# A change to a kernel

A Trainium2 kernel in raw Bass. Each change is traced through the code before it is run; then its result is given, and at the end why.

## The inputs

From the reference program:

~~~python
D_MODEL = 2048
BATCH = 1
SEQ = 512
DEPTH = 1
RNN_WIDTH = D_MODEL // 2
RNN_BLOCKS = 16
RNN_BLOCK_DIM = RNN_WIDTH // RNN_BLOCKS
CONV_WIDTH = 4
LRU_C = 8.0
N_HEADS = 8
HEAD_DIM = 128
ATTN_WIDTH = N_HEADS * HEAD_DIM
IDX_HEADS = 16
IDX_DIM = 64
INDEX_TOPK_MAX = 256
Q_BLOCK = 64
D_FF = 4 * D_MODEL
NORM_EPS = 1e-6
SPLITS = (RNN_WIDTH, RNN_WIDTH, ATTN_WIDTH, ATTN_WIDTH, ATTN_WIDTH,
          IDX_HEADS * IDX_DIM, IDX_DIM, IDX_HEADS, D_MODEL, D_MODEL)
D_IN = sum(SPLITS)
SPLIT_OFFSETS = tuple(int(o) for o in np.cumsum(SPLITS)[:-1])
kernel_name = 'hybrid_rglru_dsa_gated_block'
_drawn_inputs = setup_inputs
def setup_inputs(seed: int = 0) -> dict:
    key = jax.random.key(seed)
    ks = jax.random.split(key, 20)
    f32 = jnp.float32
    def nrm(k, shape, fan_in):
        return jax.random.normal(k, shape, f32) * (fan_in ** -0.5)
    x = jax.random.normal(ks[0], (BATCH, SEQ, D_MODEL), f32)
    norm_mix_g = 1.0 + 0.02 * jax.random.normal(ks[1], (DEPTH, D_MODEL), f32)
    w_in = nrm(ks[2], (DEPTH, D_MODEL, D_IN), D_MODEL)
    conv_w = nrm(ks[3], (DEPTH, CONV_WIDTH, RNN_WIDTH), CONV_WIDTH)
    conv_b = 0.02 * jax.random.normal(ks[4], (DEPTH, RNN_WIDTH), f32)
    w_rg_r = nrm(ks[5], (DEPTH, RNN_BLOCKS, RNN_BLOCK_DIM, RNN_BLOCK_DIM), RNN_BLOCK_DIM)
    b_rg_r = 0.02 * jax.random.normal(ks[6], (DEPTH, RNN_WIDTH), f32)
    w_rg_i = nrm(ks[7], (DEPTH, RNN_BLOCKS, RNN_BLOCK_DIM, RNN_BLOCK_DIM), RNN_BLOCK_DIM)
    b_rg_i = 0.02 * jax.random.normal(ks[8], (DEPTH, RNN_WIDTH), f32)
    u = jax.random.uniform(ks[9], (DEPTH, RNN_WIDTH), f32, 0.9, 0.999)
    a0 = u ** (1.0 / LRU_C)
    lru_lambda = jnp.log(a0) - jnp.log1p(-a0)
    w_branch_rnn = nrm(ks[10], (DEPTH, RNN_WIDTH, D_MODEL), RNN_WIDTH)
    w_branch_attn = nrm(ks[11], (DEPTH, ATTN_WIDTH, D_MODEL), ATTN_WIDTH)
    w_out = nrm(ks[12], (DEPTH, D_MODEL, D_MODEL), D_MODEL)
    norm_mlp_g = 1.0 + 0.02 * jax.random.normal(ks[13], (DEPTH, D_MODEL), f32)
    w_mlp_up = nrm(ks[14], (DEPTH, D_MODEL, D_FF), D_MODEL)
    w_mlp_down = nrm(ks[15], (DEPTH, D_FF, D_MODEL), D_FF)
    norm_final_g = 1.0 + 0.02 * jax.random.normal(ks[16], (D_MODEL,), f32)
    return {'x': x, 'norm_mix_g': norm_mix_g, 'w_in': w_in, 'conv_w': conv_w,
            'conv_b': conv_b, 'w_rg_r': w_rg_r, 'b_rg_r': b_rg_r, 'w_rg_i': w_rg_i,
            'b_rg_i': b_rg_i, 'lru_lambda': lru_lambda, 'w_branch_rnn': w_branch_rnn,
            'w_branch_attn': w_branch_attn, 'w_out': w_out, 'norm_mlp_g': norm_mlp_g,
            'w_mlp_up': w_mlp_up, 'w_mlp_down': w_mlp_down, 'norm_final_g': norm_final_g}
def setup_inputs(seed=0):
    import zlib
    import numpy as np
    out = dict(_drawn_inputs(seed))
    spreads = {}
    factors = {'b_rg_r': 48.384, 'b_rg_i': 36.994, 'norm_mlp_g': 3.154, 'norm_final_g': 8.465}
    for name, (base, spread) in spreads.items():
        noise = np.random.default_rng([zlib.crc32(name.encode()), seed]).standard_normal(out[name].shape)
        drawn = base * np.exp(spread * noise) if base else spread * noise
        out[name] = __import__('jax').numpy.asarray(drawn.astype(out[name].dtype))
    for name, factor in factors.items():
        out[name] = (out[name] * factor).astype(out[name].dtype)
    return out
~~~

## The kernel

This version passes the check below. Parts that the changes do not touch are left out, as marked.

~~~python
import numpy as np
import concourse.bass as bass
from concourse import mybir
F32 = mybir.dt.float32
F32R = mybir.dt.float32r
ACT = mybir.ActivationFunctionType
ALU = mybir.AluOpType
AX = mybir.AxisListType
P = 128
S = 512
D = 2048
RNN = D // 2
HEADS = 8
HD = 128
# ... lines 15 to 20 left out
TT = S // P
KD = D // P
# ... lines 23 to 30 left out
IKW = IDX_DIM + IDX_HEADS
# ... lines 32 to 41 left out
KP = KD // 2
# ... lines 43 to 58 left out
HALVES = [slice(0, IDX_DIM), slice(IDX_DIM, 2 * IDX_DIM)]
CHUNK_W = [P * (t + 1) for t in range(TT)]
CHUNK_O = [sum(CHUNK_W[:t]) for t in range(TT)]
PACKED = sum(CHUNK_W)
# ... lines 63 to 70 left out
class Semaphores:
    def __init__(self, nc):
# ... lines 73 to 123 left out
        self.lru_v = nc.alloc_semaphore("lru_v")
        self.lru_a = nc.alloc_semaphore("lru_a")
        self.scores_ready = nc.alloc_semaphore("scores_ready")
        self.biased = nc.alloc_semaphore("biased")
        self.negmax = nc.alloc_semaphore("negmax")
        self.exped = nc.alloc_semaphore("exped")
# ... lines 130 to 135 stand in the diff
        self.yb_hi = nc.alloc_semaphore("yb_hi")
        self.yb_lo = nc.alloc_semaphore("yb_lo")
        self.mix_ok = nc.alloc_semaphore("mix_ok")
        self.mix_hi = nc.alloc_semaphore("mix_hi")
        self.mix_lo = nc.alloc_semaphore("mix_lo")
        self.h_sp = nc.alloc_semaphore("h_sp")
# ... lines 142 to 183 left out
def hybrid_block(nc, x, g_mix, w_in, conv_w, conv_b, w_r, b_r, w_i, b_i, lam, w_br, w_ba, w_out,
# ... lines 185 to 187 left out
    def at(name, kb, shape, dt):
        return nc.alloc_sbuf_tensor_at(name, shape, dt, offset=BASE + int(kb * KB))
# ... lines 190 to 196 left out
    R3, R4 = 112, 144
# ... lines 198 to 201 left out
    score = at("score", R3 + 20, [P, PACKED - P], F32)
    work = at("work", R3 + 24.5, [P, PACKED - P], F32)
    dist = at("dist", R3 + 29, [P, S], F32)
    mix = at("mix", R3, [P, KD, S], F32)
    junk1 = at("junk1", R4, [P, D], F32)
    diag = at("diag", R4 + 16.125, [P, TT, P], F32)
    ones = at("ones", R4 + 18.125, [P, P], F32)
    rbuf = at("rbuf", R4 + 33, [P, 4, S], F32)
    ikw = at("ikw", R4 + 41, [P, S], F32)
    ikd = at("ikd", R4 + 43, [P, S], F32)
    rx = at("rx", R4, [P, KR, RXW], F32)
    yahi = at("yahi", R4, [P, KR, RXW], F32R)
    rg = at("rg", R4 + 16.125, [P, KR, S], F32)
    yalo = at("yalo", R4 + 16.125, [P, KR, S], F32R)
    lru = {n: at(f"lru_{n}", R4 + 32.125 + 4 * k, [P, 2, S], F32)
           for k, n in enumerate(["xc", "rr", "ii", "aa", "th"])}
    xclo = at("xclo", R4 + 48.125, [P, 2, S], F32R)
    bdhi = at("bdhi", R3 + 28, [P, 2, 2, P], F32R)
    bdlo = at("bdlo", R3 + 30, [P, 2, 2, P], F32R)
    yb = at("yb", R4, [P, KR, S], F32)
    khi = at("khi", R4 + 16, [P, 2, S], F32R)
    klo = at("klo", R4 + 20, [P, 2, S], F32R)
    qhi = at("qhi", R4 + 24, [P, 2, S], F32R)
# ... lines 225 to 232 stand in the diff
    h = at("h", R4, [P, TT, D], F32)
    sqjunk = at("sqjunk", 140, [P, S], F32)
    ga_tmp = at("ga_tmp", R4 + 56, [P, 2, S], F32)
    HALF = S // 2
    hs = [at(f"hs{k}", 190 + 7 * k, [P, 7, HALF], F32) for k in range(2)]
    sum_at = {0: 112, 1: 126, 2: 176, 3: 48, 4: 80, 7: 32}
# ... lines 239 to 276 left out
    par_rows = at("par_rows", R4 + 54.5, [PR_ROWS, P], F32)
    bd = at("bd", R4 + 52.5, [P, 2, 2, P], F32)
# ... lines 279 to 282 left out
    abias = at("abias", top - 5.0, [P, PACKED], F32)
# ... lines 284 to 293 left out
    stream = [nc.alloc_psum_tensor(f"stream{b}", [P, S], F32) for b in range(4)]
    aux = [nc.alloc_psum_tensor(f"aux{b}", [P, S], F32) for b in range(4)]
    bank = stream + aux
    turned = bank[1:7]
# ... lines 298 to 323 left out
    def up_bank(u, j):
        return bank[4 * (u % 2) + "ABC".index(AT[j])]
    def halves(b):
        return b[:].rearrange("p (c n) -> p c n", c=2)
    def dn_buf(g, n):
        return 0 if isinstance(g, int) and g == 0 else 1 - n
    def dn_landed(g, n):
        if isinstance(g, int) and g == 0:
# ... lines 332 to 338 left out
    def dn_bank(n, j, r):
        return bank[4 * n + r] if AT[j] == "A" else bank[(2 if AT[j] == "B" else 3) + 4 * r]
# ... lines 341 to 345 left out
    def _(sp):
        def load(n, slot, dst, src):
            if not isinstance(n, int) or n >= 2:
                sp.wait_ge(s.lo_ready, n - 1)
            sp.dma_start(dst, src).then_inc(raw_in[slot], 16)
        def blocks(n, cols, src, k0=0, units=4, j0=0):
            for j in range(j0, units):
                load(n + j, (U_IQRX + j) % 2, four(raw[(U_IQRX + j) % 2]),
                     src[:, k0 + 4 * j:k0 + 4 * j + 4, cols])
# ... lines 355 to 362 left out
        blocks(U_IQRX, bass.ds(C_IQ, 512), w_in_k, units=1)
# ... lines 364 to 385 left out
        def up_load(i, u, first):
# ... lines 387 to 389 left out
            elif u == 0:
                sp.wait_ge(s.lo_ready, U_ML - 1)
                sp.dma_start(up_b[k][:], w_up_k[:, 1, :, bass.ds(256 * i, 256)]).then_inc(s.up_b[k], 16)
                sp.wait_ge(s.lo_ready, U_ML)
                sp.dma_start(up_a[k][:], w_up_k[:, 0, :, bass.ds(256 * i, 256)]).then_inc(s.up_a[k], 16)
# ... lines 395 to 399 left out
            sp.dma_start(up_a[k][:], w_up_k[:, 0, :, bass.ds(256 * i, 256)]).then_inc(s.up_a[k], 16)
            sp.dma_start(up_b[k][:], w_up_k[:, 1, :, bass.ds(256 * i, 256)]).then_inc(s.up_b[k], 16)
# ... lines 402 to 417 left out
        def dn_load(dst, sem, st, half, c):
            sp.dma_start(dst[:], w_down_k[:, half, bass.ds(4 * (st[0]), 4), dn_cols(st[1], c)]).then_inc(sem, 16)
# ... lines 420 to 427 left out
        def load_sums(g, q):
            sp.dma_start(dsum[q][:].bitcast(F32).rearrange("p c i n -> p (c i n)"),
                         sums_d[bass.ds(g, 1), q].rearrange("a p c i n -> (a p) (c i n)")).then_inc(s.dn_s[q], 16)
# ... lines 431 to 451 left out
        def dn_loads(g, n, more, first=False):
# ... lines 453 to 477 left out
        def dn_group(g, more, first=False):
# ... lines 479 to 494 left out
    def _(pool):
# ... lines 496 to 551 left out
        def hid_sums(i, a21):
            pool.wait_ge(s.up_sq, 2 * i + 4)
            pool.tensor_tensor(hraw[:, S1], a21[:], hraw[:, A22], ALU.subtract).then_inc(s.hs_add, 1)
            pool.tensor_tensor(hraw[:, S3], hraw[:, A11], a21[:], ALU.subtract).then_inc(s.hs_add, 1)
            pool.wait_ge(s.hs_add, 4 * i + 1)
            pool.tensor_tensor(hraw[:, S2], hraw[:, S1], hraw[:, A11], ALU.subtract).then_inc(s.hs_add, 1)
# ... lines 558 to 608 left out
    def _(act):
        act.dma_start(par_rows[PR_GMIX:PR_GMIX + 16, :],
                      g_mix[0].rearrange("(c p) -> c p", p=P)).then_inc(s.gmix_in, 16)
        for row, src, n in ((PR_GMLP, g_mlp[0], 16), (PR_CB, conv_b[0], 8),
                            (PR_BR, b_r[0], 8), (PR_BI, b_i[0], 8), (PR_LAM, lam[0], 8)):
            act.dma_start(par_rows[row:row + n, :], src.rearrange("(c p) -> c p", p=P)).then_inc(s.par_in, 16)
        act.dma_start(par_rows[PR_CW:PR_CW + 32, :],
                      conv_w[0].rearrange("j (c p) -> (j c) p", p=P)).then_inc(s.par_in, 16)
        def hi(n, slot, landed, width=2048):
# ... lines 618 to 620 left out
            nc.scalar.copy(whi[slot][:, 0:width], raw[slot][:, 0:width]).then_inc(s.hi_ready, 1)
# ... lines 622 to 627 left out
        nc.scalar.copy(par[:, 0:KD], bank[0][:, 0:KD]).then_inc(s.par_ok, 1)
        act.wait_ge(s.par_ok, 1)
        for c in range(KD):
            if c == 1:
                act.wait_ge(s.ikw_in, 16)
                nc.scalar.copy(whi[0][:, 0:KP * IKW], raw[0][:, 0:KP * IKW]).then_inc(s.ikw_hi, 1)
            if c == 8:
                act.wait_ge(raw_in[0], 16)
                nc.scalar.copy(whi[0][:, KP * IKW:KD * IKW], raw[0][:, KP * IKW:KD * IKW]).then_inc(s.hi_ready, 1)
                act.wait_ge(s.par_t, 2)
                nc.scalar.copy(par[:, KD:PR_ROWS], bank[0][:, KD:PR_ROWS]).then_inc(s.par_ok, 1)
# ... lines 639 to 653 left out
        def keys():
            act.wait_ge(s.rsb_t, 1)
            nc.scalar.copy(rs_b[:], aux[1][:]).then_inc(s.rsb_ok, 1)
            act.wait_ge(s.drained, 1)
            act.dma_start(ikd[IDX_DIM:2 * IDX_DIM, :], ikw[0:IDX_DIM, :]).then_inc(s.ikd_in, 16)
            nc.scalar.copy(ikhi[0:IDX_DIM, :], ikw[0:IDX_DIM, :]).then_inc(s.ik_hi, 1)
        def keys_again():
# ... lines 661 to 663 left out
            nc.scalar.copy(ikhi[IDX_DIM:P, :], ikd[IDX_DIM:P, :]).then_inc(s.ik_hi, 1)
# ... lines 665 to 680 left out
        for i in range(2):
            for j in range(8):
# ... lines 683 to 686 left out
                for q in range(4):
                    if j == 3:
                        act.wait_ge(s.quarter, 4 * (U_IQRX + 3) + q + 1 + 32 * i)
                        for e in range(2):
                            nc.scalar.copy(iq[HALVES[e], q, e, P:S], stream[q][HALVES[e], P:S]).then_inc(s.iq_hi, 1)
# ... lines 692 to 697 left out
        for i in range(2):
# ... lines 699 to 702 left out
            for q in range(4):
                act.wait_ge(s.quarter, 4 * (U_RG + 3) + q + 1 + 16 * i)
                nc.scalar.copy(rg[:, 4 * i + q], stream[q][:]).then_inc(s.drained, 1)
# ... lines 706 to 712 left out
        for i in range(4):
# ... lines 714 to 718 left out
            nc.scalar.copy(bdhi[:], bd[:]).then_inc(s.lru_hi, 1)
            for j in range(2):
                act.wait_ge(s.lru_v, lru_dve(i, "conv3", j))
                nc.scalar.copy(yahi[:, 2 * i + j, 0:S], lru["xc"][:, j]).then_inc(s.lru_hi, 1)
            for j in range(2):
                act.wait_ge(s.lru_mm, 2 * i + j + 1)
                nc.scalar.activation(lru["rr"][:, j], aux[2 * j][:], ACT.Sigmoid, bias=par[:, bass.ds(PR_BR + 2 * i + j, 1)]).then_inc(s.lru_a, 1)
            for j in range(2):
                nc.scalar.activation(lru["ii"][:, j], aux[2 * j + 1][:], ACT.Sigmoid, bias=par[:, bass.ds(PR_BI + 2 * i + j, 1)]).then_inc(s.lru_a, 1)
            for j in range(2):
                act.wait_ge(s.lru_a, lru_act(i, "r", j))
                nc.scalar.activation(lru["aa"][:, j], lru["rr"][:, j], ACT.Exp, scale=nsp8[:, bass.ds(2 * i + j, 1)]).then_inc(s.lru_a, 1)
            for j in range(2):
                nc.scalar.activation(lru["th"][:, j], lru["rr"][:, j], ACT.Tanh, scale=sp8[:, bass.ds(2 * i + j, 1)]).then_inc(s.lru_a, 1)
# ... lines 733 to 736 left out
            for j in range(2):
                act.wait_ge(s.lru_v, lru_dve(i, "y", j))
                nc.scalar.copy(yahi[:, bass.ds(2 * i + j, 1), 0:S].rearrange("p a n -> p (a n)"), lru["xc"][:, j]).then_inc(s.lru_a, 1)
            next_hi(U_GA, 4, i, 3)
            for q in range(4):
                act.wait_ge(s.quarter, 4 * (U_GA + 3) + q + 1 + 16 * i)
                nc.scalar.copy(mix[:, 4 * i + q], stream[q][:]).then_inc(s.drained, 1)
# ... lines 744 to 748 left out
        def exp_of(H, j):
            act.wait_ge(s.negmax, 4 * H + 4)
            for t in range(TT):
                o = CHUNK_O[t]
                v = sm[:, j, o:o + CHUNK_W[t]]
                nc.scalar.activation(v, v, ACT.Exp, bias=smneg[:, 4 * j + t:4 * j + t + 1],
                                     accum_out=smsum[:, 4 * j + t:4 * j + t + 1]).then_inc(s.exped, 1)
        def pt_copy(H, banks=(2, 3, 4)):
# ... lines 757 to 762 stand in the diff
            nc.scalar.copy(dst, bank[5 + j][:]).then_inc(s.yb_done, 1)
        def head_hi(p, j, dst, scale):
# ... lines 765 to 771 stand in the diff
                exp_of(2 * (p - 1), 0)
                exp_of(2 * (p - 1) + 1, 1)
# ... lines 774 to 783 stand in the diff
                yb_copy(p - 1, 1)
        for i in range(2):
# ... lines 786 to 802 stand in the diff
                yb_copy(3, 1)
                act.wait_ge(s.yb_done, HEADS)
                for c in range(KR):
                    nc.scalar.copy(ybhi[:, c], yb[:, c]).then_inc(s.yb_hi, 1)
            next_hi(U_GB, 6, i, 3)
            for q in range(4):
                act.wait_ge(s.drained, B_GB + q + 1 + 8 * i)
                nc.scalar.activation(gb[:, q], gb[:, q], ACT.Sigmoid).then_inc(s.gb_sig, 1)
            next_hi(U_GB, 6, i, 4)
            if last:
                for c in range(KD - 4):
                    act.wait_ge(s.mix_ok, c + 1)
                    nc.scalar.copy(mhi[:, c], mix[:, c]).then_inc(s.mix_hi, 1)
            next_hi(U_GB, 6, i, 5)
        gate_b(0, True, False)
        with act.Fori(1, 3) as i:
            gate_b(i, False, False)
        gate_b(3, False, True)
        for c in range(KD - 4, KD):
            act.wait_ge(s.mix_ok, c + 1)
            nc.scalar.copy(mhi[:, c], mix[:, c]).then_inc(s.mix_hi, 1)
        def sum_raw(k):
# ... lines 825 to 828 left out
            for q, src, c in ((A11, x1[:, 0:HALF], 0), (A22, x2[:, HALF:S], 1), (A12, x2[:, 0:HALF], 1)):
                nc.scalar.activation(hs[k % 2][:, q], src, ACT.Copy,
                                     scale=par[:, PR_GMLP + 2 * k + c:PR_GMLP + 2 * k + c + 1]).then_inc(s.st_raw, 1)
        def sum_hi(k):
            act.wait_ge(s.st_add, 4 * k + 4)
            nc.scalar.copy(shi[k], hs[k % 2][:]).then_inc(s.st_hi, 1)
        def sum_hi_parts(k, parts, adds):
            act.wait_ge(s.st_add, adds)
            nc.scalar.copy(shi[k][:, parts], hs[k % 2][:, parts]).then_inc(s.st_hi, 1)
        def squares(c, tiles=(0, 1, 2, 3), done=0):
            for e, t in enumerate(tiles):
# ... lines 840 to 846 left out
        for i in range(4):
            for j in range(4):
# ... lines 849 to 852 left out
                if i == 3 and j == 2:
                    act.wait_ge(s.quarter, 4 * U_ML - 4)
                    act.wait_ge(s.up_a[0], 16)
                    nc.scalar.copy(uwhi[0][:], up_parts(0)[4][0]).then_inc(s.up_hi, 1)
# ... lines 857 to 865 left out
        def up_act(g, u, first):
# ... lines 867 to 871 left out
            for j in range(4 if first else 0, 7):
                act.wait_ge(s.up_mm, n + j + 1)
                if j == 1 and not first:
                    act.wait_ge(s.up_c, 3 * i)
                    nc.scalar.copy(snap["U3"][:], a_old).then_inc(s.up_snap, 1)
                if j == 3 and not first:
                    nc.scalar.activation(c21[:], a_old, ACT.Relu).then_inc(s.up_snap, 1)
                if j == 4 and not first:
                    act.wait_ge(s.up_c, 3 * i + 1)
                    nc.scalar.copy(snap["P1"][:], a).then_inc(s.up_snap, 1)
                if j == 5:
                    act.wait_ge(s.up_c, 3 * i + 3)
                    nc.scalar.copy(state_q[:], c).then_inc(s.up_snap, 1)
                if j == 6:
                    act.wait_ge(s.up_c, 3 * i + 2)
                    nc.scalar.copy(snap["U2"][:], a).then_inc(s.up_snap, 1)
# ... lines 888 to 893 left out
                nc.scalar.copy(uwhi[(7 * u + j) % 4][:], parts[j]).then_inc(s.up_hi, 1)
# ... lines 895 to 901 left out
        def hid_relu(g, u):
            i = 4 * g + u - 1
            begun = not isinstance(i, int) or i >= 1
# ... lines 905 to 909 left out
            a21 = h21_last if isinstance(i, int) and i == PAIRS - 1 else h21
            nc.scalar.activation(a21[:], c21[:], ACT.Square).then_inc(s.up_sq, 1)
        def hid_square(g, u):
            i = 4 * g + u - 1
            begun = not isinstance(i, int) or i >= 1
# ... lines 915 to 918 left out
        def hid_hi(g, u):
            i = 4 * g + u - 1
            act.wait_ge(s.hs_add, 4 * i + 4)
            if not isinstance(i, int) or i >= 1:
                act.wait_ge(s.hs_sph[u % 2], 32 * g + 16 * ((u - 2) // 2 + 1))
            nc.scalar.copy(hhi[:], hraw[:]).then_inc(s.hs_hi, 1)
        def first_part(j):
            nc.scalar.copy(uwhi[j][:], up_parts(0)[4][j]).then_inc(s.up_hi, 1)
# ... lines 927 to 941 left out
        nc.scalar.copy(snap["P1"][:], up_bank(0, 0)[:, 0:HALF]).then_inc(s.up_snap, 1)
# ... lines 943 to 965 left out
        def dn_act(g, n, first, last, begins=False):
            st = 2 * g + n
            for m in range(14):
# ... lines 969 to 973 left out
                if first and m == 1:
                    act.wait_ge(s.up_c, 3 * PAIRS)
                    nc.scalar.copy(snap["U3"][:], up_bank(3, 0)[:, 0:HALF]).then_inc(s.up_snap, 1)
# ... lines 977 to 1001 left out
                nc.scalar.copy(dhi[m % 7][:], parts[j]).then_inc(s.dn_hi, 1)
# ... lines 1003 to 1055 left out
    def _(dve):
        V = nc.vector
        def lo(n, slot, width=2048):
            dve.wait_ge(s.hi_ready, n + 1)
            V.tensor_tensor(wlo[slot][:, 0:width], raw[slot][:, 0:width], whi[slot][:, 0:width].bitcast(F32),
                            ALU.subtract).then_inc(s.lo_ready, 1)
# ... lines 1062 to 1065 left out
        for c in range(KD):
            if c == 1:
                dve.wait_ge(s.ikw_hi, 1)
                V.tensor_tensor(wlo[0][:, 0:KP * IKW], raw[0][:, 0:KP * IKW], whi[0][:, 0:KP * IKW].bitcast(F32),
                                ALU.subtract).then_inc(s.ikw_lo, 1)
            if c == 8:
                dve.wait_ge(s.hi_ready, 1)
                V.tensor_tensor(wlo[0][:, KP * IKW:KD * IKW], raw[0][:, KP * IKW:KD * IKW],
                                whi[0][:, KP * IKW:KD * IKW].bitcast(F32), ALU.subtract).then_inc(s.lo_ready, 1)
# ... lines 1075 to 1077 left out
            V.scalar_tensor_tensor(out=ulo[:, c], in0=turned[c % 6][:], scalar=par[:, PR_GMIX + c:PR_GMIX + c + 1],
                                   in1=uhi[:, c].bitcast(F32), op0=ALU.mult, op1=ALU.subtract).then_inc(s.feat_lo, 1)
# ... lines 1080 to 1090 left out
        def lam_op(ins):
            n_lam[0] += 1
            ins.then_inc(s.lam_step, 1)
# ... lines 1094 to 1117 left out
        def keys_lo():
            for k, src in enumerate((ikw, ikd)):
                half = slice(IDX_DIM * k, IDX_DIM * k + IDX_DIM)
                dve.wait_ge(s.ik_hi, k + 1)
                V.tensor_tensor(iklo[half, :], src[half, :], ikhi[half, :].bitcast(F32),
                                ALU.subtract).then_inc(s.ik_lo, 1)
# ... lines 1124 to 1136 left out
        for i in range(2):
            for j in range(8):
# ... lines 1139 to 1144 left out
                if j == 3:
                    for q in range(4):
                        for e in range(2):
                            dve.wait_ge(s.iq_hi, 8 * i + 2 * q + e + 1)
                            ins = V.tensor_tensor(iq[HALVES[1 - e], q, e, P:S], stream[q][HALVES[e], P:S],
                                                  iq[HALVES[e], q, e, P:S].bitcast(F32), ALU.subtract)
                        ins.then_inc(s.drained, 1)
# ... lines 1152 to 1158 left out
        def tk(ins):
            step[0] += 1
            ins.then_inc(s.topk_step, 1)
# ... lines 1162 to 1183 left out
        def one(t, i, j, a=0, b=S):
            return t[:, bass.ds(2 * i + j, 1), a:b].rearrange("p a n -> p (a n)")
        with dve.Fori(0, 4) as i:
            next_lo(U_GA, 4, i, 0)
            for j in range(2):
                V.tensor_scalar(xc[:, j], one(rx, i, j, PAD - 3, RXW - 3), par[:, bass.ds(PR_CW + 2 * i + j, 1)],
                                par[:, bass.ds(PR_CB + 2 * i + j, 1)], ALU.mult, ALU.add).then_inc(s.lru_v, 1)
            for k in range(1, 4):
                for j in range(2):
                    dve.wait_ge(s.lru_v, lru_dve(i, f"conv{k - 1}", j))
                    V.scalar_tensor_tensor(out=xc[:, j], in0=one(rx, i, j, PAD - 3 + k, RXW - 3 + k),
                                           scalar=par[:, bass.ds(PR_CW + 8 * k + 2 * i + j, 1)], in1=xc[:, j],
# ... lines 1196 to 1198 left out
            V.tensor_tensor(bdlo[:], bd[:], bdhi[:].bitcast(F32), ALU.subtract).then_inc(s.lru_lo, 1)
            for j in range(2):
                dve.wait_ge(s.lru_hi, 3 * i + j + 2)
                V.tensor_tensor(xclo[:, j], xc[:, j], one(yahi, i, j).bitcast(F32), ALU.subtract).then_inc(s.lru_lo, 1)
# ... lines 1203 to 1222 left out
            for j in range(2):
                dve.wait_ge(s.lru_a, lru_act(i, "hi", j))
                V.tensor_tensor(one(yalo, i, j), xc[:, j], one(yahi, i, j).bitcast(F32), ALU.subtract).then_inc(s.lru_v, 1)
            dve.wait_ge(s.lru_v, lru_dve(i, "lo", 1))
            next_lo(U_GA, 4, i, 3)
        with dve.Fori(0, 4) as i:
# ... lines 1229 to 1231 left out
            for q in range(4):
                m = mix[:, bass.ds(4 * i + q, 1)].rearrange("p a n -> p (a n)")
# ... lines 1234 to 1236 left out
        def soft(H, j):
            dve.wait_ge(s.scores_ready, H + 1)
            for t in range(TT):
                b, c = place[t]
                o, n = CHUNK_O[t], CHUNK_W[t]
                V.scalar_tensor_tensor(out=sm[:, j, o:o + n], in0=abias[:, o:o + n],
                                       scalar=slopes[:, bass.ds(H, 1)], in1=bank[b + 3 * j][:, c:c + n],
                                       op0=ALU.mult, op1=ALU.add).then_inc(s.biased, 1)
            for t in range(TT):
                o, n = CHUNK_O[t], CHUNK_W[t]
                dve.wait_ge(s.biased, 4 * H + t + 1)
                V.tensor_reduce(smneg[:, 4 * j + t:4 * j + t + 1], sm[:, j, o:o + n], AX.X, ALU.max,
                                negate=True).then_inc(s.negmax, 1)
        def quotient(H, j):
            dve.wait_ge(s.exped, 4 * H + 4)
            V.reciprocal(sminv[:, 4 * j:4 * j + 4], smsum[:, 4 * j:4 * j + 4]).then_inc(s.recip, 1)
            dve.wait_ge(s.recip, H + 1)
# ... lines 1254 to 1257 left out
        def kq_parts(p, j, first, hi_t, lo_t, scale, again=True):
            for m in range(2):
                dve.wait_ge(s.quarter, 4 * (U_KQ + j) + 2 * m + 2 + 16 * p)
                if again:
                    dve.wait_ge(s.kq_lo, 4 * p + first + m - 1)
                V.tensor_tensor(vf[:, m], stream[m][:], rs_b[:], ALU.mult).then_inc(s.drained, 1)
            for m in range(2):
                dve.wait_ge(s.kq_hi, first + m + 1 + 4 * p)
# ... lines 1266 to 1271 stand in the diff
            if lag:
                soft(2 * (p - 1), 0)
                soft(2 * (p - 1) + 1, 1)
                quotient(2 * (p - 1), 0)
            kq_parts(p, 1, 0, khi, klo, 1.0, lag)
# ... lines 1277 to 1283 stand in the diff
                next_lo(U_HD, 4, i, j)
            for t in range(TT):
                dve.wait_ge(s.quarter, 4 * (U_HD + 3 + 4 * i) + t + 1)
                V.tensor_scalar(vv[:, 4 * i:4 * i + 4, t], stream[t][:].rearrange("p (e d) -> p e d", e=4),
                                rs1[:, t:t + 1], None, ALU.mult).then_inc(s.drained, 1)
        heads(0, False)
        with dve.Fori(1, 4) as p:
            heads(p, True)
        def gate_b(i, first, last):
            if first:
                soft(6, 0)
                soft(7, 1)
            for j in range(3):
                next_lo(U_GB, 6, i, j)
# ... lines 1298 to 1303 stand in the diff
                    dve.wait_ge(s.yb_hi, c + 1)
                    V.tensor_tensor(yblo[:, c], yb[:, c], ybhi[:, c].bitcast(F32), ALU.subtract).then_inc(s.yb_lo, 1)
            next_lo(U_GB, 6, i, 3)
            dve.wait_ge(s.drained, B_GB + 8 * i)
            for q in range(4):
                dve.wait_ge(s.quarter, 4 * (U_GB + 3) + q + 1 + 24 * i)
                V.tensor_tensor(gb[:, q], stream[q][:], rs_b[:], ALU.mult).then_inc(s.drained, 1)
            next_lo(U_GB, 6, i, 4)
            if last:
                for c in range(KD - 4):
                    dve.wait_ge(s.mix_hi, c + 1)
                    V.tensor_tensor(mlo[:, c], mix[:, c], mhi[:, c].bitcast(F32), ALU.subtract).then_inc(s.mix_lo, 1)
            next_lo(U_GB, 6, i, 5)
            for q in range(4):
                m = mix[:, 4 * i + q] if isinstance(i, int) else \
                    mix[:, bass.ds(4 * i + q, 1)].rearrange("p a n -> p (a n)")
# ... lines 1320 to 1327 left out
        with dve.Fori(1, 3) as i:
            gate_b(i, False, False)
        gate_b(3, False, True)
        for c in range(KD - 4, KD):
            dve.wait_ge(s.mix_hi, c + 1)
            V.tensor_tensor(mlo[:, c], mix[:, c], mhi[:, c].bitcast(F32), ALU.subtract).then_inc(s.mix_lo, 1)
        def sum_adds(k):
# ... lines 1335 to 1338 left out
            V.scalar_tensor_tensor(out=v[:, S1], in0=x1[:, HALF:S], scalar=g, in1=v[:, A22], op0=ALU.mult,
                                   op1=ALU.subtract).then_inc(s.st_add, 1)
            V.scalar_tensor_tensor(out=v[:, S3], in0=x1[:, HALF:S], scalar=g, in1=v[:, A11], op0=ALU.mult,
                                   op1=ALU.subtract, reverse1=True).then_inc(s.st_add, 1)
            dve.wait_ge(s.st_add, 4 * k + 1)
            V.tensor_tensor(v[:, S2], v[:, S1], v[:, A11], ALU.subtract).then_inc(s.st_add, 1)
            dve.wait_ge(s.st_add, 4 * k + 3)
            V.tensor_tensor(v[:, S4], v[:, S2], v[:, A12], ALU.add).then_inc(s.st_add, 1)
        def sum_lo(k):
            dve.wait_ge(s.st_hi, k + 1)
            V.tensor_tensor(slo[k], hs[k % 2][:], shi[k].bitcast(F32), ALU.subtract).then_inc(s.st_lo, 1)
        def first_add(dst, x, y):
            V.tensor_tensor(dst, x, y, ALU.add).then_inc(s.up_add, 1)
        def first_lo(j):
            dve.wait_ge(s.up_hi, j + 1)
            V.tensor_tensor(uwlo[j][:], up_parts(0)[4][j], uwhi[j][:].bitcast(F32), ALU.subtract).then_inc(s.up_lo, 1)
# ... lines 1355 to 1389 left out
        def up_dve(g, u, first):
# ... lines 1391 to 1398 left out
            for j in range(3 if first else 0, 7):
                if j in (0, 2) and not first:
                    hid_out(i - 1, u - 1, j)
                if j == 0:
                    dve.wait_ge(s.up_a[u % 2], loaded)
                    if not isinstance(n, int) or n:
# ... lines 1405 to 1417 left out
                V.tensor_tensor(uwlo[k][:], parts[j], uwhi[k][:].bitcast(F32), ALU.subtract).then_inc(s.up_lo, 1)
                if j == 0 and (not isinstance(i, int) or i >= 2):
                    hid_lo(i - 2)
        def hid_out(i, u, j):
            dve.wait_ge(s.up_mm, 7 * i + 8 + j)
            dve.wait_ge(s.up_snap, 5 * i + {0: 1, 2: 4}[j])
            if j == 0:
                dve.wait_ge(s.up_sq, 2 * i + 2)
                if isinstance(i, int) and i == 0:
                    dve.wait_ge(s.ss2_ok, 16)
            parts = [(up_bank(u, 3), 0, snap["P1"], ALU.add)] if j == 0 else \
                [(up_bank(u, 5), 1, snap["U2"], ALU.subtract), (None, 2, snap["U3"], ALU.subtract)]
# ... lines 1430 to 1436 left out
        def hid_lo(i):
            dve.wait_ge(s.hs_hi, i + 1)
            V.tensor_tensor(hlo[:], hraw[:], hhi[:].bitcast(F32), ALU.subtract).then_inc(s.hs_lo, 1)
        def last_add(k, dst, raws, adds=None):
# ... lines 1441 to 1446 left out
            if dst == S1:
                ins = V.scalar_tensor_tensor(out=v[:, S1], in0=x1[:, HALF:S], scalar=g, in1=v[:, A22],
                                             op0=ALU.mult, op1=ALU.subtract)
            elif dst == S3:
                ins = V.scalar_tensor_tensor(out=v[:, S3], in0=x1[:, HALF:S], scalar=g, in1=v[:, A11],
                                             op0=ALU.mult, op1=ALU.subtract, reverse1=True)
            elif dst == S2:
                ins = V.tensor_tensor(v[:, S2], v[:, S1], v[:, A11], ALU.subtract)
            else:
                ins = V.tensor_tensor(v[:, S4], v[:, S2], v[:, A12], ALU.add)
            ins.then_inc(s.st_add, 1)
        def last_lo(k, parts, count):
            dve.wait_ge(s.st_hi, count)
            V.tensor_tensor(slo[k][:, parts], hs[k % 2][:, parts], shi[k][:, parts].bitcast(F32),
                            ALU.subtract).then_inc(s.st_lo, 1)
# ... lines 1462 to 1499 left out
        def dn_dve(g, n, first, begins=False):
            st = 2 * g + n
            for m in range(14):
# ... lines 1503 to 1569 left out
                V.tensor_tensor(dlo[m % 7][:], parts[j], dhi[m % 7][:].bitcast(F32), ALU.subtract).then_inc(s.dn_lo, 1)
# ... lines 1571 to 1622 left out
    def _(pe):
        T = nc.tensor
# ... lines 1625 to 1627 left out
        def products(dst, pairs, first, last):
            n = len(pairs)
            for k, (ah, al, bh, bl) in enumerate(pairs):
                T.matmul(dst, ah, bh, start=first and k == 0, stop=False)
                T.matmul(dst, ah, bl, start=False, stop=False)
                ins = T.matmul(dst, al, bh, start=False, stop=last and k == n - 1)
            return ins
        def all_four(d):
            return [d - 4 + m + 1 for m in range(4)]
        def feature_unit(n, slot, hi_t, lo_t, k0, first, last, free, t0=0):
# ... lines 1638 to 1655 left out
        def feature_block(base, i, per, off, units, hi_t, lo_t, free, after=(), t0=0):
# ... lines 1657 to 1662 left out
        def turn_last():
            pe.wait_ge(s.st_raw, 3 * 6)
            pe.wait_ge(s.st_add, 4 * 6 - 2)
            for t in range(TT):
                pe.wait_ge(s.drained, B_WO + 4 * 3 + t + 1)
                for k in (6, 7):
                    for c in range(2):
                        ins = T.transpose(aux[2 * (k % 2) + c][:, P * t:P * t + P],
                                          h[:, t, P * (2 * k + c):P * (2 * k + c) + P], ident[:])
                    if t == TT - 1:
                        ins.then_inc(s.st_t, 1)
        def turn_h(k):
# ... lines 1675 to 1678 left out
            for c in range(2):
                for t in range(TT):
                    ins = T.transpose(aux[2 * (k % 2) + c][:, P * t:P * t + P],
                                      h[:, t, P * (2 * k + c):P * (2 * k + c) + P], ident[:])
            ins.then_inc(s.st_t, 1)
# ... lines 1684 to 1688 left out
        def turn_x(c):
# ... lines 1690 to 1692 left out
            for t in range(TT):
                ins = T.transpose(turned[c % 6][:, P * t:P * t + P], xt[:, t, P * c:P * c + P], ident[:])
            ins.then_inc(s.feat_t, 1)
        for _ in range(12):
            T.transpose(bank[7][:, 0:P], ident[:], ident[:])
        pe.wait_ge(s.gmix_in, 16)
        T.transpose(bank[0][:, 0:KD], par_rows[0:KD, :], ident[0:KD, 0:KD]).then_inc(s.par_t, 1)
        for _ in range(10):
            T.transpose(bank[7][:, 0:P], ident[:], ident[:])
        def index_key(c):
# ... lines 1703 to 1707 left out
            ins = products(aux[3][0:IKW, :], [(wh[:, c], wl[:, c], u_hi[c], u_lo[c])], c == 0, c == KD - 1)
            if c % 4 == 3:
                ins.then_inc(s.quarter, 1)
        for c in range(4):
            turn_x(c)
        for keys, tiles in (((0, 1), (4, 5)), ((2,), (6, 7)), ((3, 4), (8, 9)), ((5, 6), (10, 11)),
# ... lines 1714 to 1718 left out
            if tiles == (6, 7):
                pe.wait_ge(s.par_in, 16 * 6)
                pe.wait_ge(s.par_ok, 1)
                T.transpose(bank[0][:, 0:PR_ROWS], par_rows[:], ident[0:PR_ROWS, 0:PR_ROWS]).then_inc(s.par_t, 1)
        def spread_rs():
            pe.wait_ge(s.zeros_ok, 4)
            pe.wait_ge(s.diag_ok, TT)
            for t in range(TT):
                ins = T.matmul(aux[1][:, P * t:P * t + P], ones[:], diag[:, t], start=True, stop=True)
            ins.then_inc(s.rsb_t, 1)
        def turn_iw():
            pe.wait_ge(s.drained, 1)
            for t in range(1, TT):
                ins = T.transpose(aux[0][:, IKW * (t - 1):IKW * t], ikw[0:IKW, P * t:P * t + P], ident[0:IKW, 0:IKW])
            ins.then_inc(s.iwt, 1)
        def idx_step(i, st):
            j, t = st // 3, 1 + st % 3
            for hh in range(2):
# ... lines 1737 to 1739 left out
                T.matmul(aux[b][:, 0:n], iq[:, j, hh, c], ikhi[:, 0:n], start=True, stop=False)
                T.matmul(aux[b][:, 0:n], iq[:, j, hh, c], iklo[:, 0:n], start=False, stop=True).then_inc(s.idx_mm, 1)
# ... lines 1742 to 1756 left out
        with loop(0, 4) as i:
            def lru_gates():
                for j in range(2):
                    pe.wait_ge(s.lru_lo, 3 * i + j + 2)
                    xh, xl = yahi[:, bass.ds(2 * i + j, 1), 0:S].rearrange("p a n -> p (a n)"), xclo[:, j]
                    for gate in range(2):
                        bh, bl = bdhi[:, j, gate], bdlo[:, j, gate]
                        ins = products(aux[2 * j + gate][:], [(bh, bl, xh, xl)], True, True)
                    ins.then_inc(s.lru_mm, 1)
# ... lines 1766 to 1770 left out
        def pair_unit(n, slot, half, free):
            pe.wait_ge(s.lo_ready, n + 1)
            wh, wl = eight(whi[slot]), eight(wlo[slot])
            for m in range(2):
# ... lines 1775 to 1777 left out
                for k0 in (0, 4):
                    products(stream[m][:], [(wh[:, k, c], wl[:, k, c], u_hi[8 * half + k], u_lo[8 * half + k])
# ... lines 1780 to 1782 left out
        def head_scores(p, first=False):
            for j in range(2):
# ... lines 1785 to 1787 left out
                for t in (3, 2, 0, 1):
                    b, c = place[t]
                    n = CHUNK_W[t]
                    qs = slice(P * t, P * t + P)
                    ins = products(bank[b + 3 * j][:, c:c + n],
                                   [(qhi[:, j, qs], qlo[:, j, qs], khi[:, j, 0:n], klo[:, j, 0:n])], True, True)
                ins.then_inc(s.scores_ready, 1)
# ... lines 1795 to 1801 stand in the diff
                    pe.wait_ge(s.yb_done, HEADS - 1)
                for t in range(kc, TT):
                    o = CHUNK_O[t] + P * kc
# ... lines 1805 to 1815 stand in the diff
            d = B_KQ + 4 * p
            pair_unit(n, U_KQ % 2, 0, d - 2 if lag else d - 4)
            if lag:
                head_scores(p - 1, first)
            pair_unit(n + 1, (U_KQ + 1) % 2, 1, 0)
            if lag:
                turn_p(2 * (p - 1), 0)
            pair_unit(n + 2, U_KQ % 2, 0, d)
            if lag:
                values(2 * (p - 1), 0)
                turn_p(2 * (p - 1) + 1, 1)
            pair_unit(n + 3, (U_KQ + 1) % 2, 1, 0)
            if lag:
                values(2 * (p - 1) + 1, 1)
# ... lines 1830 to 1832 left out
        heads(0, False)
        heads(1, True, True)
        heads(2, True)
        heads(3, True)
        head_scores(3)
        def gate_b(i, first):
# ... lines 1839 to 1846 left out
            if first:
                for j, after in enumerate((after0, after1, after2, lambda: None)):
# ... lines 1849 to 1872 left out
        def up_pe(i, u, first):
# ... lines 1874 to 1877 left out
            for j, q0, q1 in steps:
# ... lines 1879 to 1889 left out
                for q in range(q0, q1):
                    wh, wl, sh, sl = uwhi[k][:, q], uwlo[k][:, q], shi[q][:, j], slo[q][:, j]
                    if AT[j] != "A":
                        if q:
                            T.matmul(dst, wl, sh, start=False, stop=False, skip_group_check=True)
                        ins = T.matmul(both(q), wh, both_parts(q, j), start=opens and q == 0, stop=q == KP - 1,
                                       skip_group_check=True)
                        if q == 0:
                            T.matmul(dst, wl, sh, start=False, stop=False, skip_group_check=True)
                        continue
                    T.matmul(dst, wh, sh, start=opens and q == 0, stop=False, skip_group_check=not opens)
                    T.matmul(dst, wh, sl, start=False, stop=False, skip_group_check=not opens)
                    ins = T.matmul(dst, wl, sh, start=False, stop=q == KP - 1, skip_group_check=not opens)
                if q1 == KP:
                    ins.then_inc(s.up_mm, 1)
# ... lines 1905 to 1909 left out
        def dn_rows(n, j, r, halves_of):
# ... lines 1911 to 1913 left out
            for hf in halves_of:
                for q in range(2):
# ... lines 1916 to 1918 left out
                    T.matmul(dst, sh, wh, start=opens and i == 0, stop=False, skip_group_check=not opens)
                    T.matmul(dst, sh, wl, start=False, stop=False, skip_group_check=not opens)
                    ins = T.matmul(dst, sl, wh, start=False, stop=i == 3, skip_group_check=not opens)
            return ins
        def dn_pe(g, n, last):
            st = 2 * g + n
            for m in range(10 if last else 14):
# ... lines 1926 to 1937 left out
                for r in range(2):
                    ins = dn_rows(n, j, r, (hf,))
                ins.then_inc(s.dn_mm, 1)
# ... lines 1941 to 1972 left out
~~~

## The check

Each version is built for the chip and then run in the instruction-level simulator with its race detector on. The run must end, and the outputs must be finite and agree with the reference within bounds. A version can fail by a data race, a semaphore race, a deadlock, NaN or inf, wrong values, a read of memory that it has not written, or a refusal by the build. The simulator fills memory that was never written with NaN and refuses most reads of bytes that still belong to an earlier tile.

## Change 1, to the kernel above

~~~diff
--- before.py
+++ after.py
@@ -130,6 +130,9 @@
         self.recip = nc.alloc_semaphore("recip")
         self.normed = nc.alloc_semaphore("normed")
         self.p_t = nc.alloc_semaphore("p_t")
+        self.vt_hi = nc.alloc_semaphore("vt_hi")
+        self.vt_lo = nc.alloc_semaphore("vt_lo")
+        self.pt_lo = nc.alloc_semaphore("pt_lo")
         self.pt_done = nc.alloc_semaphore("pt_done")
         self.av_ready = nc.alloc_semaphore("av_ready")
         self.yb_done = nc.alloc_semaphore("yb_done")
@@ -225,8 +228,11 @@
     qlo = at("qlo", R4 + 28, [P, 2, S], F32R)
     vf = at("vf", R4 + 32, [P, 2, S], F32)
     vv = at("vv", R4, [P, HEADS, TT, HD], F32)
+    vhi = at("vhi", R4 + 36, [P, TT, HD], F32R)
+    vlo = at("vlo", R4 + 38, [P, TT, HD], F32R)
     sm = at("sm", R4 + 40, [P, 2, PACKED], F32)
-    pt = at("pt", R4 + 50, [P, PACKED], F32)
+    pt = at("pt", R4 + 50, [P, PACKED], F32R)
+    ptlo = at("ptlo", R4 + 55, [P, PACKED], F32R)
     ybhi = at("ybhi", R4 + 16, [P, KR, S], F32R)
     yblo = at("yblo", R4 + 32, [P, KR, S], F32R)
     gb = at("gb", R4 + 48, [P, 4, S], F32)
@@ -757,6 +763,11 @@
             for b, (o, n) in enumerate(((0, 512), (512, 512), (1024, 256))):
                 act.wait_ge(s.p_t, H + 1)
                 nc.scalar.copy(pt[:, o:o + n], bank[banks[b]][:, 0:n]).then_inc(s.pt_done, 1)
+        def v_hi(H, first=False):
+            if not first:
+                act.wait_ge(s.av_ready, H)
+            src = vv[:, H] if isinstance(H, int) else vv[:, bass.ds(H, 1)].rearrange("p a t d -> p (a t) d")
+            nc.scalar.copy(vhi[:], src).then_inc(s.vt_hi, 1)
         def yb_copy(p, j):
             act.wait_ge(s.av_ready, 2 * p + j + 1)
             dst = yb[:, 2 * p + j] if isinstance(p, int) else yb[:, bass.ds(2 * p + j, 1)].rearrange("p a n -> p (a n)")
@@ -765,7 +776,7 @@
             for m in range(2):
                 act.wait_ge(s.drained, B_KQ + j + m + 4 * p)
                 nc.scalar.activation(dst[:, m], vf[:, m], ACT.Copy, scale=scale).then_inc(s.kq_hi, 1)
-        def heads(p, lag):
+        def heads(p, lag, first=False):
             next_hi(U_KQ, 4, p, 0)
             next_hi(U_KQ, 4, p, 1)
             if lag:
@@ -774,10 +785,12 @@
             head_hi(p, 1, khi, 1.0)
             next_hi(U_KQ, 4, p, 2)
             if lag:
+                v_hi(2 * (p - 1), first)
                 pt_copy(2 * (p - 1))
             next_hi(U_KQ, 4, p, 3)
             if lag:
                 yb_copy(p - 1, 0)
+                v_hi(2 * (p - 1) + 1)
                 pt_copy(2 * (p - 1) + 1)
             head_hi(p, 3, qhi, HD ** -0.5)
             if lag:
@@ -786,17 +799,20 @@
             for j in range(4):
                 next_hi(U_HD, 4, i, j)
         heads(0, False)
-        with act.Fori(1, 4) as p:
+        heads(1, True, True)
+        with act.Fori(2, 4) as p:
             heads(p, True)
         def gate_b(i, first, last):
             next_hi(U_GB, 6, i, 0)
             if first:
                 exp_of(6, 0)
                 exp_of(7, 1)
+                v_hi(6)
                 pt_copy(6, (4, 7, 6))
             next_hi(U_GB, 6, i, 1)
             if first:
                 yb_copy(3, 0)
+                v_hi(7)
                 pt_copy(7, (4, 7, 5))
             next_hi(U_GB, 6, i, 2)
             if first:
@@ -1266,6 +1282,15 @@
                 V.scalar_tensor_tensor(out=lo_t[:, m], in0=vf[:, m], scalar=scale,
                                        in1=hi_t[:, m].bitcast(F32), op0=ALU.mult,
                                        op1=ALU.subtract).then_inc(s.kq_lo, 1)
+        def v_rest(H):
+            dve.wait_ge(s.vt_hi, H + 1)
+            src = vv[:, H] if isinstance(H, int) else vv[:, bass.ds(H, 1)].rearrange("p a t d -> p (a t) d")
+            V.tensor_tensor(vlo[:], src, vhi[:].bitcast(F32), ALU.subtract).then_inc(s.vt_lo, 1)
+        def pt_rest(H, banks=(2, 3, 4)):
+            for b, (o, n) in enumerate(((0, 512), (512, 512), (1024, 256))):
+                dve.wait_ge(s.pt_done, 3 * H + b + 1)
+                V.tensor_tensor(ptlo[:, o:o + n], bank[banks[b]][:, 0:n], pt[:, o:o + n].bitcast(F32),
+                                ALU.subtract).then_inc(s.pt_lo, 1)
         def heads(p, lag):
             next_lo(U_KQ, 4, p, 0)
             next_lo(U_KQ, 4, p, 1)
@@ -1277,7 +1302,13 @@
             if lag:
                 quotient(2 * (p - 1) + 1, 1)
             next_lo(U_KQ, 4, p, 2)
+            if lag:
+                v_rest(2 * (p - 1))
+                pt_rest(2 * (p - 1))
             next_lo(U_KQ, 4, p, 3)
+            if lag:
+                v_rest(2 * (p - 1) + 1)
+                pt_rest(2 * (p - 1) + 1)
             kq_parts(p, 3, 2, qhi, qlo, HD ** -0.5)
         for i in range(2):
             for j in range(4):
@@ -1298,6 +1329,11 @@
                 if first and j == 0:
                     quotient(6, 0)
                     quotient(7, 1)
+                    v_rest(6)
+                    pt_rest(6, (4, 7, 6))
+                if first and j == 1:
+                    v_rest(7)
+                    pt_rest(7, (4, 7, 5))
             if first:
                 dve.wait_ge(s.av_ready, HEADS)
                 for c in range(KR):
@@ -1795,7 +1831,7 @@
         def turn_p(H, j, banks=(2, 3, 4)):
             pe.wait_ge(s.normed, 4 * H + 4)
             if j == 1:
-                pe.wait_ge(s.pt_done, 3 * H)
+                pe.wait_ge(s.pt_lo, 3 * H)
             for kc in (0, 1, 3, 2):
                 b, c = [(banks[0], 0), (banks[1], 0), (banks[2], 0), (banks[1], 384)][kc]
                 if kc == 2 and banks[2] == 5:
@@ -1805,11 +1841,13 @@
                     ins = T.transpose(bank[b][:, c + P * (t - kc):c + P * (t - kc) + P], sm[:, j, o:o + P], ident[:])
             ins.then_inc(s.p_t, 1)
         def values(H, j):
-            pe.wait_ge(s.pt_done, 3 * H + 3)
+            pe.wait_ge(s.vt_lo, H + 1)
+            pe.wait_ge(s.pt_lo, 3 * H + 3)
             for kc in range(TT):
                 o = [0, 512, 1024, 896][kc]
                 n = S - P * kc
-                ins = T.matmul(bank[5 + j][:, P * kc:S], vv[:, H, kc], pt[:, o:o + n], start=kc == 0, stop=kc == 3)
+                ins = products(bank[5 + j][:, P * kc:S], [(vhi[:, kc], vlo[:, kc], pt[:, o:o + n], ptlo[:, o:o + n])],
+                               kc == 0, kc == 3)
             ins.then_inc(s.av_ready, 1)
         def heads(p, lag, first=False):
             n = U_KQ + 4 * p
~~~

### Trace

1. The diff, in order.
 - Semaphores `vt_hi`, `vt_lo`, `pt_lo` are added.
 - `vhi` (R4+36), `vlo` (R4+38) and `ptlo` (R4+55) are added. `pt` becomes F32R.
 - ACT: `v_hi(H)` copies `vv[:, H]` to `vhi`. It is called before each `pt_copy`. `heads(1, True, True)` is peeled from the loop, which becomes Fori(2, 4).
 - DVE: `v_rest` writes `vlo`. `pt_rest` reads the P banks and `pt` and writes `ptlo`. Both are called in `heads` and in the first `gate_b`.
 - PE: `turn_p` for j == 1 waits on `pt_lo`. `values` waits on `vt_lo` and `pt_lo` and uses `products`.

2. Space. PACKED = 128+256+384+512 = 1280, so 5 KiB in fp32. In KiB: `vv` is 144..160, `khi` to `qlo` 160..176, `vf` 176..180, `vhi` 180..182, `vlo` 182..184, `sm` 184..194, `pt` 194..199, `ptlo` 199..204. None of these overlap. Does `ptlo` hit `abias` at `top - 5.0`? `top` is left out. `ga_tmp` is 200..204. By its name and place `abias` is made from the scores before `mix` overwrites them, and it lives until `soft`, so it should avoid 200..204. It must also avoid `pt` at 194..199, and a 5 KiB tensor below 200 would overlap that. It therefore lies at 204 or above. The small tensors of lines 239 to 282 are unseen.

3. Earlier users of the new bytes. 180..184 held `rbuf` and the `lru` tensors; their uses precede the heads in the program order of ACT and DVE. 200..204 is `ga_tmp`, whose uses are left out. The first new writes come in `heads(1)`, after a whole `heads(0)` with drained and quarter handshakes between the engines. The printed lines show no open access.

4. Later users. `yblo` is 176..192, over `vhi` and `vlo`. `gb` is 192..200, over `pt` and 1 KiB of `ptlo`. DVE writes both after `dve.wait_ge(s.av_ready, HEADS)`, and the eighth `av_ready` follows the last PE reads of all four operands. Closed.

5. `yb` is at R4, the same bytes as `vv`: head H of each has 512 elements. Could `yb_copy` of head H destroy `vv[:, H]` before ACT or DVE reads it? `yb_copy` waits `av_ready` H+1. `values(H)` waited `pe.wait_ge(s.vt_lo, H + 1)`, which follows the DVE read, which follows `vt_hi`. Closed.

6. Shapes and first writers. `vv[:, H]` is [P, 4, 128]. The dynamic form rearranges [P, 1, 4, 128] to the same, matching `vhi`. `vhi` is written whole by ACT, `vlo` whole by DVE, and `ptlo` in pieces 0..512, 512..1024, 1024..1280, which is complete. The PE operand is `vhi[:, kc]`, [128, 128], with `pt` of widths 512, 384, 256, 128 at 0, 512, 1024, 896. Source columns: kc 3 sits at column 384 of the second bank, so 512+384 = 896. Correct.

7. Operand legality. `pt_rest` has one PSUM input and one SBUF input; the Trainium skill's PSUM page allows VectorE one PSUM tensor input. Outputs are in SBUF. All four matmul operands are F32R, as in `head_scores`, which already uses 128 columns. ACT and DVE write the F32R tensors, as with `khi` and `klo`.

8. Accumulation. `products(..., kc == 0, kc == 3)` starts only on the first of 12 matmuls, which covers all 512 columns of `bank[5 + j]`. The narrower ones add, and the final one stops. The sum is vhi·pt + vhi·ptlo + vlo·pt; only lo times lo is lost, which is small. Values stay close.

9. Bank collisions. Does DVE read a bank while ACT reads it? `dve.wait_ge(s.pt_done, 3 * H + b + 1)` makes DVE follow the ACT copy of that same bank. ACT meanwhile reads the next bank, and (2,3,4), (4,7,6), (4,7,5) are each distinct. PE `values` writes bank 5 or 6 after all three `pt_lo` increments, so the use of bank 6 by head 6's P and by head 7's output is ordered.

10. Bank reuse by PE. `turn_p(1, 1)` waits `pt_lo` >= 3, all of head 0. `turn_p(3, 1)` waits 9, all of heads 0 to 2. `turn_p(7, 1)` waits 21. For even H, the preceding odd `values` waited `3 * H + 3`, for example 6 before head 2's scores. Therefore `head_scores`, which follows on PE, cannot overwrite banks still read by `pt_rest`. For `turn_p(7, 1)` bank 5 also needs the old output gone: the condition `banks[2] == 5` waits `yb_done` >= 7. `turn_p(6)` waits `normed` 28, and both `soft` calls precede that on DVE. Closed.

11. SBUF reuse. `v_hi(H)` waits `av_ready` >= H: `values(H-1)` is done with `vhi`, and through `vt_lo` so is `v_rest(H-1)`. `first` skips this only for head 0. `v_rest(H)` follows `vt_hi` H+1, hence after `values(H-1)` read `vlo`. `pt_copy(H)` waits `p_t` H+1, and that turn follows `values(H-1)` on PE; the Trainium skill says matmuls complete in program order. `v_hi` has waited `av_ready` H just before anyway. `ptlo` inherits this through `pt_done`. PE reads `pt` after `pt_lo`, which follows `pt_done`. Closed.

12. Deadlock, p = 1. ACT: `v_hi(0)` has no wait; `pt_copy(0)` waits `p_t` 1. PE gives that after units n and n+1 and `normed` 4, which DVE gives in `quotient(0, 0)`, before its new waits. DVE then does `next_lo` 2, `v_rest(0)`, `pt_rest(0)`, giving `vt_lo` 1 and `pt_lo` 3. PE runs unit n+2. Is its low part ready? The body of `next_lo` is left out, but whether call 2 serves unit n+2 or n+3, unit n+2 is served before `v_rest`. PE passes `values(0)`, then `turn_p(1, 1)` with `pt_lo` 3. ACT passes `yb_copy`, `v_hi(1)` with `av_ready` 1, and `pt_copy(1)` with `p_t` 2.

13. DVE then does `next_lo` 3, whose high part ACT made before `yb_copy`, then `v_rest(1)` and `pt_rest(1)`. PE runs unit n+3 and `values(1)` on `pt_lo` 6. `kq_parts(p, 3)` needs unit n+3, issued before `values(1)`, and ACT `head_hi(3)` comes after `pt_copy(1)`. No cycle. p = 2: `v_hi(2)` waits `av_ready` 2, already required by the previous `yb_copy`. p = 3 runs with H = 4, 5 in the same way. The peeled call on ACT uses integers, which `v_hi` and `yb_copy` handle.

14. First `gate_b`. DVE: `next_lo` 0, quotients, head 6, `next_lo` 1, head 7, `next_lo` 2, then `av_ready` 8. ACT: `pt_copy(6)` precedes `next_hi` 1, and `pt_copy(7)` precedes `next_hi` 2. The contents of `after0` to `after2` are left out. With the turn of 6, then values 6 and turn 7, then values 7, each `pt_lo` wait (21, 21, 24) is fed by DVE work placed before the weight that the following unit needs. ACT already needed these turns at the same points. No cycle shows.

15. Semaphores. `vt_hi` is raised by ACT alone, `vt_lo` and `pt_lo` by DVE alone, and none is cleared. Totals are 8, 8 and 24, matching the last waits. The allocator's remaining count is unseen.

16. Weighing. No certain fault is found. The riskiest new access is DVE's second read of the P banks against the next transpose, closed by `pe.wait_ge(s.pt_lo, 3 * H)` and by `pe.wait_ge(s.pt_lo, 3 * H + 3)`. What remains is unseen small tensors at 180..184 or 199..200. The forecast is a pass.

Verdict before the run: it passes the check (chance of passing: 86 in 100).

### Result

The version read memory that it had not written, or went out of bounds.

~~~text
RuntimeError: Attempt to read data for sbuf tensor abias_177 (id: 134) accessed memory that's potentially conflicting with
  - ptlo_96 (line 192, 
~~~

## Trying a fix

The uncut first line says that a read of `abias_177` (id 134) met bytes now held by `ptlo_96`; line 192 belongs to `ptlo_96`, and the rest is cut. The change placed `ptlo` at `R4 + 55`, 199..204 KiB. `soft` reads `abias` for every head pair, so `pt_rest(0)` likely spoils it before `soft(2, 0)`. Step 2 inferred from `ga_tmp` that `abias` lies above 204; the run refutes that, although `top` is unseen. A repair needs 5 KiB idle from `pt_rest(H)` through `values(H)`. The printed heads layout fills 144..199, but `sm[:, j]` is idle then: `turn_p(H, j)` has read it, and `soft(H + 2, j)` rewrites it after new scores. Aliasing it therefore adds no bytes. `vhi` and `vlo` at 180..184 show no such overlap.

~~~diff
--- before.py
+++ after.py
@@ -233,5 +233,5 @@
     sm = at("sm", R4 + 40, [P, 2, PACKED], F32)
     pt = at("pt", R4 + 50, [P, PACKED], F32R)
-    ptlo = at("ptlo", R4 + 55, [P, PACKED], F32R)
+    ptlo = at("ptlo", R4 + 40, [P, 2, PACKED], F32R)
     ybhi = at("ybhi", R4 + 16, [P, KR, S], F32R)
     yblo = at("yblo", R4 + 32, [P, KR, S], F32R)
@@ -1287,8 +1287,8 @@
             src = vv[:, H] if isinstance(H, int) else vv[:, bass.ds(H, 1)].rearrange("p a t d -> p (a t) d")
             V.tensor_tensor(vlo[:], src, vhi[:].bitcast(F32), ALU.subtract).then_inc(s.vt_lo, 1)
-        def pt_rest(H, banks=(2, 3, 4)):
+        def pt_rest(H, j, banks=(2, 3, 4)):
             for b, (o, n) in enumerate(((0, 512), (512, 512), (1024, 256))):
                 dve.wait_ge(s.pt_done, 3 * H + b + 1)
-                V.tensor_tensor(ptlo[:, o:o + n], bank[banks[b]][:, 0:n], pt[:, o:o + n].bitcast(F32),
+                V.tensor_tensor(ptlo[:, j, o:o + n], bank[banks[b]][:, 0:n], pt[:, o:o + n].bitcast(F32),
                                 ALU.subtract).then_inc(s.pt_lo, 1)
         def heads(p, lag):
@@ -1305,9 +1305,9 @@
             if lag:
                 v_rest(2 * (p - 1))
-                pt_rest(2 * (p - 1))
+                pt_rest(2 * (p - 1), 0)
             next_lo(U_KQ, 4, p, 3)
             if lag:
                 v_rest(2 * (p - 1) + 1)
-                pt_rest(2 * (p - 1) + 1)
+                pt_rest(2 * (p - 1) + 1, 1)
             kq_parts(p, 3, 2, qhi, qlo, HD ** -0.5)
         for i in range(2):
@@ -1331,8 +1331,8 @@
                     quotient(7, 1)
                     v_rest(6)
-                    pt_rest(6, (4, 7, 6))
+                    pt_rest(6, 0, (4, 7, 6))
                 if first and j == 1:
                     v_rest(7)
-                    pt_rest(7, (4, 7, 5))
+                    pt_rest(7, 1, (4, 7, 5))
             if first:
                 dve.wait_ge(s.av_ready, HEADS)
@@ -1847,5 +1847,5 @@
                 o = [0, 512, 1024, 896][kc]
                 n = S - P * kc
-                ins = products(bank[5 + j][:, P * kc:S], [(vhi[:, kc], vlo[:, kc], pt[:, o:o + n], ptlo[:, o:o + n])],
+                ins = products(bank[5 + j][:, P * kc:S], [(vhi[:, kc], vlo[:, kc], pt[:, o:o + n], ptlo[:, j, o:o + n])],
                                kc == 0, kc == 3)
             ins.then_inc(s.av_ready, 1)
~~~

`ptlo` becomes [P, 2, PACKED] over `sm` at 184..194, leaving `abias` alone. `pt_rest(H, j)` writes after `pt_done`, hence after the transposes of `sm[:, j]`. The next `soft` on that half waits for scores that PE issues after `values(H)`, and rewrites all 1280 columns before any read. `yblo` and `gb` still wait for `av_ready` 8. The new risk is the alternating aliasing; `rx` and `yahi` already share bytes slice by slice. A fault hidden in the first `gate_b` remains possible. Chance of passing: 88 in 100.

The patched version passed the check.

The run confirms that `ptlo` over `sm` clears `abias`, and the check found no second fault behind the first, with all hunks tested together; the patched version was not run on a chip. The patch cures the fault, adds no wait and keeps all three products. That `soft(2, 0)` was the spoiled reader remains likely, since `top` is left out. No other printed place needs mending.

## Why change 1 failed

The deciding rule is a bound on addresses. The Trainium skill's SBUF page gives 224 − 16 ≈ 208 KiB usable. With offsets counted from the start of that space, `abias` at `top - 5.0` starts at 203 or lower, so it cannot lie above a tensor that ends at 204. `BASE` and `top` are left out, so this bound rests on that reading of the offsets; the message by itself shows that the two tensors share bytes.

Before the change the last attention buffer was `pt`, which ends at 199. `abias` stayed whole through every `soft` because nothing written in that phase reached it.

A chip would be harmed too (not run): the bias table would hold residues of P for the later heads, and no printed line rebuilds it.

The trace in hindsight. Step 2 went wrong. It asked the right question, then wrote "It therefore lies at 204 or above". It took for granted that the allocation of `abias` avoids `ga_tmp`; avoiding `pt` alone would only have put it at 199 or above. Adding the 5 KiB would have refuted it: 204 + 5 = 209, above the 208 usable.

Step 3's "no open access" for 199..204 considered earlier users only and left out the still-live `abias`. Step 16 placed the leftover risk at 180..184 or 199..200 and missed the upper end of `ptlo`. The ordering checks in steps 9 to 11 hold, and they also serve the patched version, but order could not make `ptlo` safe at its first address.

To carry over. When a change places a buffer at a fixed offset near the top of SBUF, bound any tensor placed at `top - size` by the usable 208 KiB and compare that bound with the new buffer's end, for every tensor still read later.
